# Layer with two seven-product feed-forwards and a linear-plus-latent attention mixer

A Trainium2 kernel in Tile, and a series of changes to it. Each change is traced through the code, then its result is given.

`ffn` runs 22 gate/up jobs and 12 down-projection jobs, nearly all of them as seven half-size products emitted by `seven`; the first `plain` jobs use ordinary block products. Each float32 operand is kept as a high and a low float32r part, and TensorE accumulates three partial products per pair in PSUM. Callbacks registered with `later` run when `seven` pops the list of their (job, step) key; for each pair of hidden tiles `sums` forms differences `ta` and `tb`, stores them or only their high halves to the DRAM tiles `ts`, and stores already split operands to `sp`. `feed` brings the down-projection operands back from `hid`, `ts` and `sp`, three windows of hidden pairs in turn. Tile derives semaphore waits from recorded reads and writes, while `_InOrder` keeps the instructions issued through one of its wrappers in code order.

## The inputs

The reference program's inputs, by name, type and shape:

~~~text
x: float32 [1, 1024, 1024]
p: float32 [1, 1, 1024, 256]
ffn1_norm: float32 [1, 1024]
ffn1_w_in: float32 [1, 1024, 5632]
ffn1_w_out: float32 [1, 2816, 1024]
mix_norm: float32 [1, 1024]
mix_w_in: float32 [1, 1024, 6872]
gla_alpha_w: float32 [1, 16, 512]
gla_alpha_b: float32 [1, 512]
gla_out_norm: float32 [1, 1024]
gla_w_out: float32 [1, 1024, 1024]
ckv_norm: float32 [1, 128]
dsa_w_out: float32 [1, 1024, 1024]
rel_bias: float32 [32, 8]
mix_w_out: float32 [1, 1024, 1024]
ffn2_norm: float32 [1, 1024]
ffn2_w_in: float32 [1, 1024, 5632]
ffn2_w_out: float32 [1, 2816, 1024]
ple_norm: float32 [1, 1024]
ple_w_gate: float32 [1, 1024, 1024]
ple_w_proj: float32 [1, 256, 1024]
final_norm: float32 [1024]
~~~

## The kernel

This version passes the check below. Parts that the changes do not touch are left out, as marked.

~~~python
import collections
import math
from contextlib import ExitStack
import numpy as np
import concourse.bass as bass
import concourse.tile as tile
from concourse import mybir
F32 = mybir.dt.float32
FR = mybir.dt.float32r
U8 = mybir.dt.uint8
I32 = mybir.dt.int32
AF = mybir.ActivationFunctionType
ALU = mybir.AluOpType
AX = mybir.AxisListType
NOSYNC = mybir.DependencyInfo(mybir.DependencyClass.NoSync, mybir.DependencyReason.DATA)
PSUM = bass.MemoryType.PSUM
DRAM = bass.MemoryType.DRAM
P = 128
T = 1024
KD = 8
NF = 22
KP = KD // 2
FP = NF // 2
WINDOWS = ((0, 4), (4, 8), (8, 11))
ORDER = (0, 1, 2, 3, 4, 5, 6, 7)
AHEAD = 4
EPS = 1e-6
TOPK_PACE = 7.0
LAT_SHARE = 0.99
H = 4
LEVELS = (1, 2, 4, 8, 16, 32, 64)
AH = 8
SCALE = 128.0 ** -0.5
LOW31 = 2 ** 31 - 1
TINY = 2.0 ** -126
SIGNED = 6
TOPK_ROUND = 5.0
FUTURE = -2.0e38
NEG = -1.0e30
SEVEN = (1, 5, 6, 3, 7, 2, 4)
BLOCKS = ((1, 1), (2, 1), (1, 2), (2, 2)), ((1, 1), (1, 2), (2, 1), (2, 2))
BANK = {1: 0, 6: 0, 7: 0, 4: 0, 5: 1, 3: 1, 2: 2}
G1, GM, G2, GP, GF, GO = (8 * i for i in range(6))
GAB, GCK, NG = 48, 52, 53
MISC, IQ, DKV, GQ, GK, GV, DQ, GR, GT = 0, 1, 5, 6, 10, 14, 22, 30, 38
def F(ap):
    return ap.bitcast(F32)
class Layer:
    def __init__(self, tc, a):
        self.tc, self.nc, self.a = tc, tc.nc, a
        self.pe = None
        self.te, self.ve, self.ac, self.pl = (_InOrder(tc, getattr(tc.nc, e)) for e in ("tensor", "vector", "scalar", "gpsimd"))
    def pool(self, name, bufs=1, side=None, space=None):
        kw = {}
        if space is not None:
            kw["space"] = space
        if space is not DRAM:
            kw["reuse_waits"] = "tile"
        if side is not None:
            kw["side"] = side
        cm = self.tc.tile_pool(name=name, bufs=bufs, **kw)
        return cm
    def unit(self, pool, tag, name, dtype=F32, bufs=None, shape=(P, T)):
        kw = {} if bufs is None else {"bufs": bufs}
        return pool.tile(list(shape), dtype, tag=tag, name=name, **kw)
    def banks(self, **tags):
        if self.pe is not None:
            self.pe.close()
        self.pe = ExitStack()
        self.pp = self.pe.enter_context(self.pool("ps" + "".join(tags), space=PSUM))
        self.tags = tags
        self.turn = {"d": 0, "s": 0}
    def psum(self, shape, dtype, tag=None, name=None):
        if tag in self.tags:
            return self.pp.tile(shape, dtype, tag=tag, name=name, bufs=self.tags[tag])
        more = {"d": "e", "s": "t"}[tag]
        own = {"d": 2, "s": 1}[tag]
        n = own + self.tags.get(more, 0)
        i = self.turn[tag]
        self.turn[tag] = (i + 1) % n
        if i < own:
            return self.pg.tile(shape, dtype, tag=tag, name=name, bufs=own)
        return self.pp.tile(shape, dtype, tag=more, name=name, bufs=self.tags[more])
    def raw(self, src, kt, small=None):
        if small is not None:
            raw = small.tile([P, kt * P], F32, tag="m", name="wr")
        else:
            raw = self.wp.tile([P, kt * P], F32, tag="wr", name="wr", bufs=4)
        self.nc.sync.dma_start(raw, src)
        return raw
    def weight(self, src, kt, small=None, ac=None, eng=None, raw=None):
# ... lines 92 to 94 left out
        if small is not None:
            wh, wl = (small.tile([P, kt * P], FR, tag="m", name=n) for n in ("wh", "wl"))
        else:
            wh, wl = (self.wp.tile([P, kt * P], FR, tag="w", name=n, bufs=5) for n in ("wh", "wl"))
# ... lines 99 to 101 left out
    def dense(self, src, kt, xs, w=None, halves=(0, 1), te=None, mid=None, order=None):
        te = te or self.nc.tensor
        wh, wl = w or self.weight(src, kt)
        ps = {h: self.psum([P, 512], F32, tag="d", name="pd") for h in halves}
        for i, k in enumerate(order or range(kt)):
            self.column(te, ps, (wh, wl), k, xs[k], i == 0, i == kt - 1)
            if mid is not None and i == kt - 3:
                next(mid, None)
        return [(slice(h * 512, h * 512 + 512), ps[h]) for h in halves]
    def column(self, te, ps, w, k, x, first, last):
        (wh, wl), (xh, xl) = w, x
        ks = slice(k * P, (k + 1) * P)
        for ww, moving in ((wh, (xh, xl)), (wl, (xh,))):
            for h in ps:
                for v in moving:
                    te.matmul(ps[h], ww[:, ks], v[:, h * 512:h * 512 + 512],
                              start=first and ww is wh and v is xh, stop=last and ww is wl)
    def split(self, src, pool, tag, gain=None, ac=None, eng=None):
        ac, eng = ac or self.nc.scalar, eng or self.nc.vector
        xh = pool.tile([P, T], FR, tag=tag, name="xh")
        xl = pool.tile([P, T], FR, tag=tag, name="xl")
# ... lines 123 to 129 left out
        return xh, xl
    def rfactor(self, ss, n, out, direct=True, c0=0, c1=8):
        for _ in self.rsteps(ss, n, out, self.nc.tensor, direct, c0, c1):
            pass
    def rsteps(self, ss, n, out, te, direct=True, c0=0, c1=8):
        nc = self.nc
        nb = c1 - c0
        r = self.rp.tile([P, 8], F32, tag="r8", name="r8", bufs=2)[:, :nb]
# ... lines 138 to 155 left out
        rt = self.rp.tile([P, P], F32, tag="rt", name="rt", bufs=1)
        nc.vector.tensor_copy(rt[:nb, :], pt[:nb, :P])
        row = self.dr.tile([nb, P], F32, name="d_r")
        nc.sync.dma_start(row, rt[:nb, :])
        w = row[:, :]
        nc.sync.dma_start(out[:, c0 * P:c1 * P], bass.AP(w.tensor, w.offset, [[0, P], [1, nb * P]]))
    def products(self, a, w, plain):
        jobs = [_Job(a[w + "i"][f], KP, f < plain) for f in range(NF)]
        for wi, (k0, k1) in enumerate(WINDOWS):
            jobs += [_Job(a[f"{w}o{wi}"][n], k1 - k0) for n in range(KP)]
        return jobs
    def start(self, jobs, between=None):
        self.jobs, self.plain = jobs, sum(j.plain for j in jobs)
        self.loaded, self.ready, self.todo = 0, [], collections.defaultdict(list)
        self.next = (0, 0)
        self.load7(between)
    def load7(self, between=None):
        if self.loaded < len(self.jobs):
            j = self.jobs[self.loaded]
            self.loaded += 1
            for r, row in ((1, (1, 1)), (0, (2, 1))) if between else ((0, (2, 1)), (1, (1, 1))):
                t = self.wp.tile([P, 1024], F32, tag="wr", name="wr", bufs=4)
# ... lines 178 to 183 left out
    def sums7(self, job, step, eng=None):
# ... lines 185 to 191 left out
        if p != 7:
            j.w[p] = self.wsp.tile([P, 512], F32, tag="ws", name="ws")[:, :j.n]
        (eng or self.pl).tensor_tensor(j.w[p], x, y, op=op)
    def headrest(self, src, n):
        w = self.wp.tile([P, 2, 512], FR, tag="w", name="w", bufs=5)
        self.ac.activation(w[:, 0, :n], src, AF.Copy)
        self.ve.tensor_tensor(w[:, 1, :n], src, F(w[:, 0, :n]), op=ALU.subtract)
        return w
    def split7(self):
        job, q = self.next
        if job < len(self.jobs):
            j = self.jobs[job]
            self.ready.append(self.headrest(j.blk[BLOCKS[job][q]] if j.plain else j.w[SEVEN[q]], j.n))
            self.next = (job, q + 1) if q < (3 if j.plain else 6) else (job + 1, 0)
    def seven(self, job):
        j, ps = self.jobs[job], {}
        for q, p in enumerate(SEVEN):
            at = BANK[p]
            new = at not in ps
            if new:
                ps[at] = self.psum([P, 512], F32, tag="d", name="pd")
            w = self.ready.pop(0)
            for i in range(j.n // P):
                x = j.ops[p][i]
                for ww, half in ((0, 0), (0, 1), (1, 0)):
                    self.te.matmul(ps[at], w[:, ww, i * P:(i + 1) * P], x[:, half * 512:half * 512 + 512],
                                   start=new and i == 0 and ww == 0 and half == 0,
                                   stop=(i + 1) * P == j.n and ww == 1, skip_group_check=True)
            j.done(p, ps[at])
            self.split7()
            step = q - 3 if job == self.plain else q
            if 0 <= step < 4:
                self.sums7(job + 1, step, self.ve if job in self.crowded else None)
            if step == 3:
                self.load7()
            for f in self.todo.pop((job, q), []):
                f()
            yield q
    def later(self, job, q, f):
        self.todo[job + q // 7, q % 7].append(f)
    def head(self, src, pool, tag, gain=None):
        o = pool.tile([P, T], FR, tag=tag, name="xo")
        if gain is None:
            self.ac.activation(o[:, :512], src, AF.Copy)
        else:
            self.ac.activation(o[:, :512], src, AF.Copy, scale=gain)
        return o
    def rest(self, o, src, gain=None):
        if gain is None:
            self.ve.tensor_tensor(o[:, 512:], src, F(o[:, :512]), op=ALU.subtract)
        else:
            self.ve.scalar_tensor_tensor(o[:, 512:], src, gain, F(o[:, :512]), op0=ALU.mult, op1=ALU.subtract)
    def part(self, src, pool, tag):
        o = self.head(src, pool, tag)
        self.rest(o, src)
        return o
    def ffn(self, x, square, R, rs, gain2, d, keep, pool, hp, xa, follow, beside=None):
        nc = self.nc
        plain = self.plain
        lo, hi = slice(0, 512), slice(512, 1024)
        self.crowded = [NF + w * KP - i for w in range(len(WINDOWS)) for i in (1, 0)]
        place = x.place
        def m(name="m"):
            return pool.tile([P, 512], F32, tag="m", name=name)
        if plain:
            self.split7()
            x.tile(0)
            self.split7()
            x.tile(1)
            self.split7()
            self.split7()
            for j in range(2, KD):
                x.tile(j)
# ... lines 265 to 269 left out
            self.load7()
            x.sums(5)
            x.scaled()
            x.bare(6)
# ... lines 274 to 276 left out
            for i in range(3):
                self.sums7(plain, i, self.ve)
            x.bare(7)
            x.bare(4)
        ops = [{p: [None] * (k1 - k0) for p in SEVEN} for k0, k1 in WINDOWS]
        H = [None] * KD
        hid, ts, sp = d["hid"], d["ts"], d["sp"]
        def apart(p, j):
            return p in (5, 6) and j < FP - 1
        def source(p, j):
            t, h = {1: (hid[2 * j], lo), 2: (hid[2 * j + 1], lo), 3: (hid[2 * j + 1], hi), 5: (ts[2 * j], lo),
                    4: (ts[2 * j], hi), 6: (ts[2 * j + 1], lo), 7: (ts[2 * j + 1], hi)}[p]
            return t[:, h]
        def dues(wi):
            k0, k1 = WINDOWS[wi]
            split = [not apart(p, j) for p in SEVEN for j in range(k0, k1)]
            n = sum(split)
            return [sum(sum(split[:c + 1]) <= min(n, -(-n * t // 12)) for c in range(len(split))) for t in range(14)]
        def feed(wi):
            k0, k1 = WINDOWS[wi]
            todo = [(p, i) for p in SEVEN for i in range(k1 - k0)]
            n, asked = len(todo), []
            def ask():
                while todo and sum(t is not None for t, _, _ in asked) < 6:
                    p, i = todo.pop(0)
                    t = None
                    if not apart(p, k0 + i):
                        t = m("b")
                        nc.sync.dma_start(t, source(p, k0 + i))
                    asked.append((t, p, i))
            ask()
            yield 0
            for c in range(n):
                ask()
                t, p, i = asked.pop(0)
                if t is None:
                    pl, tag = place(p)
                    ops[wi][p][i] = o = pl.tile([P, T], FR, tag=tag, name="xo")
                    nc.sync.dma_start(F(o), sp[2 * (k0 + i) + p - 5])
                else:
                    ops[wi][p][i] = self.part(t, *place(p))
                yield c + 1
        def bring(n):
            for j in (2 * n, 2 * n + 1):
                H[j] = hp.tile([P, T], F32, tag="h", name="hr")
                nc.sync.dma_start(H[j], (keep or self.a["xT"])[j])
        us = {}
        def sums(f, at=0):
            b1, b2 = us.pop(f - 1), us.pop(f)
            def store(p, src):
                if apart(p, f // 2):
                    xh, xl = (pool.tile([P, 512], FR, tag="m", name="m") for _ in range(2))
                    self.ac.activation(xh, src, AF.Copy)
                    self.ve.tensor_tensor(xl, src, F(xh), op=ALU.subtract)
                    for h, t in ((lo, xh), (hi, xl)):
                        nc.sync.dma_start(sp[2 * (f // 2) + p - 5][:, h], F(t))
            ta, tb = (hp.tile([P, T], F32, tag="h", name="ts") for _ in range(2))
            self.later(f + 1, at + 2, lambda: (
                self.ve.tensor_tensor(ta[:, lo], b1[:, hi], b1[:, lo], op=ALU.subtract),
                self.pl.tensor_tensor(tb[:, hi], b2[:, hi], b1[:, hi], op=ALU.subtract)))
            part = hi if apart(5, f // 2) else slice(0, T)
            self.later(f + 1, at + 3, lambda: store(5, ta[:, lo]))
            self.later(f + 1, at + 4, lambda: self.ve.tensor_tensor(tb[:, lo], b2[:, hi], ta[:, lo], op=ALU.subtract))
            self.later(f + 1, at + 5, lambda: (
                self.pl.tensor_tensor(ta[:, hi], b2[:, lo], tb[:, lo], op=ALU.subtract), store(6, tb[:, lo]),
                nc.sync.dma_start(ts[f - 1][:, part], ta[:, part]), nc.sync.dma_start(ts[f][:, part], tb[:, part])))
        def hidden(f):
            g = pool.tile([P, T], F32, tag="t", name="g")
            if f == 0:
                us[f] = pool.tile([P, T], F32, tag="t", name="u")
            tt = self.ve.tensor_tensor
            def times_r(t, h):
                (self.ve if f in self.crowded else self.pl).tensor_tensor(t, t, R[:, h], op=ALU.mult)
            def final(A):
                u = us[f]
                self.ve.scalar_tensor_tensor(u[:, lo], A, 0.5, g[:, lo], op0=ALU.mult, op1=ALU.mult)
                nc.sync.dma_start(hid[f], u)
                if f % 2:
                    sums(f)
            def done(p, ps):
                if p == 5 and f:
                    us[f] = hp.tile([P, T], F32, tag="h", name="u")
                u = us.get(f)
                if p in (1, 5, 6):
                    t, h = {1: (g, lo), 5: (u, hi), 6: (g, hi)}[p]
                    self.ac.activation(t[:, h], ps, AF.Copy)
                elif p == 7:
                    tt(u[:, hi], u[:, hi], ps, op=ALU.add)
                    self.ac.activation(g[:, hi], g[:, hi], AF.Silu)
                    times_r(g[:, hi], hi)
                elif p == 4:
                    self.ve.scalar_tensor_tensor(u[:, hi], u[:, hi], 0.5, g[:, hi], op0=ALU.mult, op1=ALU.mult)
                    self.ac.activation(g[:, lo], g[:, lo], AF.Silu)
                    times_r(g[:, lo], lo)
                    self.later(f + 1, 1, lambda: final(ps))
                else:
                    h = lo if p == 2 else hi
                    tt(g[:, h], g[:, h], ps, op=ALU.add)
                    tt(g[:, h], g[:, h], R[:, h], op=ALU.mult)
            def first(p, ps):
                if p == 3:
                    held.append(ps)
                    return
                if p == 7:
                    next(rs, None)
                    done(3, held.pop())
                done(p, ps)
            held = []
            return done if f or plain else first
        def added(n, begin):
            def done(p, ps):
                i, h = {1: (0, lo), 5: (1, hi), 6: (0, hi), 3: (0, hi), 7: (1, hi), 2: (0, lo), 4: (1, lo)}[p]
                if begin and p == 1:
                    for x in (2 * n, 2 * n + 1):
                        H[x] = hp.tile([P, T], F32, tag="h", name="hr")
                t = H[2 * n + i][:, h]
                if begin and p in (1, 5, 6, 4):
                    self.ac.activation(t, ps, AF.Copy)
                else:
                    self.ve.tensor_tensor(t, t, ps, op=ALU.add)
            return done
        def late(x, h):
            t = m()
            nc.sync.dma_start(t, (keep or self.a["xT"])[x][:, h])
            self.later(NF + 2, 2 * x + (h is hi), lambda: self.ve.tensor_tensor(H[x][:, h], H[x][:, h], t, op=ALU.add))
        for f in range(plain, NF):
            self.jobs[f].ops = x.xs
        for wi in range(len(WINDOWS)):
            for n in range(KP):
                j = self.jobs[NF + wi * KP + n]
                j.ops, j.done = ops[wi], added(n, wi == 0 and n == 0)
        pps, ws = [], []
        def matmuls(f, kp, i, a, h, first, last):
            w, o, ps = ws[f][a + 1, i + 1], x.alone[2 * kp + i, h], pps[f][a, h]
            ks = slice(kp * P, (kp + 1) * P)
            for ww, v in ((0, 0), (0, 512), (1, 0)):
                self.te.matmul(ps, w[:, ww, ks], o[:, v:v + 512], start=first and ww == 0 and v == 0,
                               stop=last and ww == 1)
        def evacuate(f):
            g = pool.tile([P, T], F32, tag="t", name="g")
            u = us[f] = (pool.tile([P, T], F32, tag="t", name="u") if f + 1 < plain else
                         hp.tile([P, T], F32, tag="h", name="u"))
            for a, t in enumerate((g, u)):
                for h in (lo, hi):
                    self.ve.tensor_tensor(t[:, h], pps[f][a, h.start], R[:, h], op=ALU.mult)
            self.ac.activation(g, g, AF.Silu)
            self.ve.scalar_tensor_tensor(u, u, 0.5, g, op0=ALU.mult, op1=ALU.mult)
            nc.sync.dma_start(hid[f], u)
            if f % 2:
                sums(f, 3)
        if plain:
            pps.append({(a, h): self.psum([P, 512], F32, tag="d", name="pd") for a in range(2) for h in (0, 512)})
            ws.append({b: self.ready.pop(0) for b in BLOCKS[0]})
            for kp in range(KP):
                for a, i in ((a, i) for a in range(2) for i in range(2)) if kp == KP - 1 else \
                        ((a, i) for i in range(2) for a in range(2)):
                    for h in (0, 512):
                        matmuls(0, kp, i, a, h, kp == 0 and i == 0, kp == KP - 1 and i == 1)
            pps.append({})
            ws.append({b: self.ready.pop(0) for b in BLOCKS[1]})
            for a, h in ((0, 0), (0, 512), (1, 0), (1, 512)):
                if (a, h) == (1, 0):
                    next(rs, None)
                elif (a, h) == (0, 512):
                    next(rs)
                    x.heads(6)
                    x.rests(6)
                elif (a, h) == (1, 512):
                    evacuate(0)
                pps[1][a, h] = self.psum([P, 512], F32, tag="d", name="pd")
                for kp in range(KP):
                    for i in range(2):
                        matmuls(1, kp, i, a, h, kp == 0 and i == 0, kp == KP - 1 and i == 1)
            for _ in range(3):
                self.split7()
            self.sums7(plain, 3, self.ve)
            self.split7()
            self.later(plain, 0, lambda: (x.heads(7), x.rests(7)))
            self.later(plain, 1, lambda: (x.heads(4), x.rests(4, (0, 1))))
            self.later(plain, 2, lambda: (x.rests(4, (2, 3))))
            self.later(plain, 4, lambda: evacuate(1))
        else:
            end = KD - 1
            self.later(0, 0, lambda: (x.tile(end, (0,)), x.bare(7, (KP - 1,))))
            self.later(0, 1, lambda: (x.heads(7), x.rests(7), x.tile(end, (1,))))
            self.later(0, 2, lambda: (next(rs), x.bare(4, (KP - 1,)), x.heads(4)))
            self.later(0, 3, lambda: x.rests(4))
        feeds, made, turn = None, 0, 0
        follow, raws, xn = list(follow), [], None
        for job in range(plain, len(self.jobs)):
            if job < NF:
                self.jobs[job].done = hidden(job)
            out = job - NF
            last = job == len(self.jobs) - 1
            if out + 1 in (0, KP, 2 * KP):
                wi = (out + 1) // KP
                made, turn = 0, 0
                total, freed = 7 * (WINDOWS[wi][1] - WINDOWS[wi][0]), self.jobs[job].n // P
                due = dues(wi)
            if out == 2 * KP:
                square, Rn, rsn = self.squares(pool)
                xn = [None] * KD
            def take(*js):
                for j in js:
                    xn[j] = self.split(H[j], xa, "x", gain2 + j, self.ac, self.ve)
            for q in self.seven(job):
                if feeds is not None and out + 1 not in (-1, KP - 1, 2 * KP - 1):
                    turn += 1
                    while made < min(total, due[turn], freed * turn):
                        made = next(feeds)
                    if made == total:
                        feeds = None
                if out + 2 in (0, KP, 2 * KP) and q == 5:
                    feeds = feed((out + 2) // KP)
                    next(feeds)
                if 0 <= out < KP - 1 and q == 2:
                    bring(out + 1)
                if out == 1 and q in (3, 5):
                    for h in (lo, hi):
                        late(q // 4, h)
                if out > 2 * KP and q in (2, 4):
                    j = 2 * (out - 2 * KP - 1) + (q == 4)
                    square(j, H[j])
                    if j < 2:
                        take(j)
                if last:
                    if q < len(follow):
                        raws.append(self.raw(follow[q], KD))
                    if q in (4, 6) and raws:
                        self.first.append(self.weight(None, KD, ac=self.ac, eng=self.ve, raw=raws.pop(0)))
                    take(*{0: (2,), 3: (3, 4), 5: (5,), 6: (6, 7)}.get(q, ()))
                    if q == 2 and beside is not None:
                        beside()
        for j in (KD - 2, KD - 1):
            square(j, H[j])
        return H, xn, Rn, rsn
    def squares(self, tpool):
        ss = self.unit(self.rp, "ss", "ss", bufs=1)
        R = self.unit(self.rp, "R", "R", bufs=1)
        def square(j, h, tpool=tpool):
            if j == 0:
                self.ac.activation(ss, h, AF.Square)
            else:
                sq = self.unit(tpool, "t", "sq")
                self.ac.activation(sq, h, AF.Square)
                self.ve.tensor_tensor(ss, ss, sq, op=ALU.add)
        return square, R, self.rsteps(ss, T, R, self.te)
    def run(self):
# ... lines 525 to 528 left out
        self.pg = es.enter_context(self.pool("psg", space=PSUM))
        self.dr = dr = es.enter_context(self.pool("dr", space=DRAM))
        self.weng = nc.vector
        d = {}
        for nm, n in (("h", 8), ("q", 4), ("k", 4), ("v", 8), ("sgr", 8), ("dq", 8), ("gate", 16),
                      ("og", 16), ("od", 16), ("hid", NF), ("h2", KD)):
            d[nm] = [dr.tile([P, T], F32, name=f"d_{nm}{i}") for i in range(n)]
        d["sp"] = [dr.tile([P, T], F32, name=f"d_sp{i}") for i in range(2 * (FP - 1))]
        d["ts"] = [dr.tile([P, T], F32, name=f"d_ts{i}") for i in range(NF)]
        d["dkv"] = dr.tile([P, T], F32, name="d_dkv")
        d["bias"] = dr.tile([P, AH, 256], F32, name="d_bias")
        d["rel"] = dr.tile([AH, 384], F32, name="d_rel")
# ... lines 541 to 548 left out
        self.gains = cp.tile([P, NG], F32, name="gains")
# ... lines 550 to 552 left out
        def load(j):
            hj = self.unit(hp, "h", f"h{j}")
            nc.sync.dma_start(hj, a["xT"][j])
            hs.append(hj)
        self.start(self.products(a, "w1", 2), [lambda: load(0), lambda: load(1)])
        for j in range(2, KD):
            load(j)
        self.load7()
        self.ident = cp.tile([P, P], F32, name="ident")
        nc.sync.dma_start(self.ident, a["consts"][:, 0:128])
        self.ones = cp.tile([P, P], F32, name="ones")
        nc.vector.memset(self.ones, 1.0)
        self.mhalf = cp.tile([P, 16], F32, name="mhalf")
# ... lines 566 to 600 left out
        def begin():
            self.start(self.products(a, "w2", 0))
            for i in (0, 1, 3, 2):
                self.sums7(0, i, self.ve)
# ... lines 605 to 619 left out
        def embedding():
            for j in range(2):
                pj = self.unit(fp, "t", "pj")
                nc.sync.dma_start(pj, a["pT"][j])
                pxs.append(self.split(pj, fp, "xb"))
# ... lines 625 to 629 left out
            def gate(n):
                return self.dense(a["wpg"][n], KD, xs, halves=(half,))[0][1]
            def proj(n, te=None):
                return self.dense(None, 2, pxs, w=self.weight(a["wpp"][n], 2, fp), halves=(half,), te=te)[0][1]
# ... lines 634 to 690 left out
    def mixer_in(self, xs, R, d, mk, mv):
# ... lines 692 to 694 left out
        cm = mk.tile([P, P], F32, name="cm")
        nc.sync.dma_start(cm, a["consts"][:, 256:384])
        self.m1 = mk.tile([P, 256], F32, name="m1")
# ... lines 698 to 702 left out
        def proj(i, **kw):
            return self.dense(wm[i], KD, xs, **kw)
# ... lines 705 to 708 left out
        self.misc = misc = mi.tile([P, T], F32, name="misc")
        for hs, pm in first[0]:
            nc.vector.tensor_tensor(misc[:, hs], pm, R[:, hs], op=ALU.mult)
        zero = mv.tile([P, T], F32, tag="ev", name="zero", bufs=2)
        nc.vector.memset(zero, 0.0)
        kst = mx.tile([P, T], FR, name="kst")
        kz0 = mx.tile([P, T], FR, name="kz0")
        kz1 = mx.tile([P, T], FR, name="kz1")
        klo = mx.tile([P, T], FR, tag="rl", name="klo", bufs=2)
# ... lines 718 to 725 left out
        iw = mx.tile([P, 8, 8], F32, name="iw")
        sc = [None, None] + [mk.tile([P, (b + 1) * P], F32, name=f"sc{b}") for b in range(2, 8)]
        self.sc = sc
        def index_query(n):
            q = mv.tile([P, T], F32, tag="ev", name="iq", bufs=2)
            for hs, pq in proj(IQ + n) if n else first[1]:
                nc.vector.tensor_tensor(q[:, hs], pq, R[:, hs], op=ALU.mult)
            qh = [mx.tile([P, T], FR, tag="qh", name="qh", bufs=4) for _ in range(2)]
            ql = mx.tile([P, T], FR, tag="ql", name="ql", bufs=2)
# ... lines 735 to 741 left out
        def index_score(n, qh, ql):
            for b in range(2, 8):
                nk = (b + 1) * P
                bs = slice(b * P, (b + 1) * P)
                for i in range(2):
# ... lines 747 to 755 left out
                    r = mx.tile([P, T], F32, tag="rl", name="relu", bufs=2)
# ... lines 757 to 774 left out
        dkv = mv.tile([P, T], F32, tag="ev", name="dkv", bufs=2)
# ... lines 776 to 790 left out
        for t, _ in enumerate(self.project(todo, xs, R, mv)):
            while spent < TOPK_PACE * (t + 1):
                got = next(rounds, None)
                if got is None:
                    break
                spent += got
            if t < 24 and t % 6 == 5:
                while next(gla):
                    pass
        for _ in rounds:
            pass
        eg.close()
    def topk(self, sc, cm, mv):
        nc = self.nc
        bl = range(2, 8)
        by_sign = range(SIGNED, 8)
        def small(name, dtype=F32):
            return mv.tile([P, 6], dtype, name=f"k_{name}")
        key, cand, flip, inc = (small(n, I32) for n in ("key", "cand", "flip", "inc"))
        t, s, thr, nil = small("t"), small("s"), small("thr"), small("nil", I32)
        yes = small("yes", U8)
        junk = [mv.tile([P, T], U8, name=f"k_junk{i}") for i in range(2)]
        for b in bl:
            nc.vector.tensor_tensor(sc[b][:, b * P:], sc[b][:, b * P:], cm, op=ALU.add)
            nc.vector.memset(thr[:, b - 2:b - 1], 510.5 - (b + 1) * P if b in by_sign else 256.0)
        nc.vector.memset(key, 0)
        nc.vector.memset(nil, 0)
        nc.vector.memset(t, 0.0)
        ti = t.bitcast(I32)
        ve = _InOrder(self.tc, nc.vector)
        def count(bit, signed):
            blocks = by_sign if signed else range(2, SIGNED)
            c = slice(blocks[0] - 2, blocks[-1] - 1)
            if bit < 31:
                ve.tensor_scalar(cand[:, c], key[:, c], 1 << bit, None, op0=ALU.bitwise_or)
                ve.tensor_tensor(ti[:, c], cand[:, c], flip[:, c], op=ALU.bitwise_xor)
            for b in blocks:
                x, n = slice(b - 2, b - 1), (b + 1) * P
                if signed:
                    nc.scalar.activation(junk[1][:, :n], sc[b], AF.Sign, bias=t[:, x], accum_out=s[:, x])
                else:
                    ve.tensor_scalar(junk[0][:, :n], sc[b], t[:, x], None, op0=ALU.is_ge, op1=ALU.add,
                                     accum_out=s[:, x])
        def update(bit, signed):
            c = slice(SIGNED - 2, 6) if signed else slice(0, SIGNED - 2)
            ve.tensor_tensor(t[:, c], s[:, c], thr[:, c], op=ALU.is_ge)
            ve.tensor_scalar(inc[:, c], t[:, c], -2.0 ** 31 if bit == 31 else 2.0 ** bit, None, op0=ALU.mult)
            ve.tensor_tensor(key[:, c], key[:, c], inc[:, c], op=ALU.bitwise_or)
            if bit == 31:
                ve.tensor_scalar(flip[:, c], key[:, c], 31, None, op0=ALU.arith_shift_right)
                ve.tensor_scalar(flip[:, c], flip[:, c], LOW31, None, op0=ALU.bitwise_xor)
                ve.tensor_scalar(flip[:, c], flip[:, c], LOW31 if signed else -2 ** 31, None,
                                 op0=ALU.bitwise_and if signed else ALU.bitwise_or)
        count(31, True)
        for bit in range(31, -1, -1):
            count(bit, False)
            update(bit, False)
            update(bit, True)
            if bit:
                count(bit - 1, True)
            yield TOPK_ROUND
        c = slice(SIGNED - 2, 6)
        nc.vector.tensor_scalar(flip[:, c], flip[:, c], -2 ** 31, None, op0=ALU.bitwise_xor)
        junk = junk[0]
        lo, up = small("lo", I32), small("up", I32)
        nc.vector.tensor_scalar(lo, key, 0xffff, None, op0=ALU.bitwise_and)
        nc.vector.tensor_scalar(up, key, 16, None, op0=ALU.logical_shift_right)
        nc.vector.tensor_scalar(lo, lo, 1, None, op0=ALU.add)
        nc.vector.tensor_scalar(cand, lo, 16, None, op0=ALU.logical_shift_right)
        nc.vector.tensor_tensor(up, up, cand, op=ALU.add)
        nc.vector.tensor_scalar(lo, lo, 0xffff, None, op0=ALU.bitwise_and)
        nc.vector.tensor_scalar(up, up, 16, None, op0=ALU.logical_shift_left)
        nc.vector.tensor_tensor(cand, lo, up, op=ALU.bitwise_or)
        v, nx = small("v"), small("nx")
        for o, k in ((v, key), (nx, cand)):
            nc.vector.tensor_tensor(o.bitcast(I32), k, flip, op=ALU.bitwise_xor)
            nc.vector.tensor_scalar(t, o, -1.0, None, op0=ALU.mult)
            nc.vector.tensor_tensor(t, t, o, op=ALU.max)
            nc.vector.tensor_scalar(yes, t, TINY, None, op0=ALU.is_lt)
            nc.vector.copy_predicated(o.bitcast(I32), yes, nil)
        yield 2.0
        need = small("need")
        for b in bl:
            n, c = (b + 1) * P, slice(b - 2, b - 1)
            nc.vector.tensor_scalar(junk[:, :n], sc[b], nx[:, c], None, op0=ALU.is_ge, op1=ALU.add,
                                    accum_out=s[:, c])
            yield n / 900
        nc.vector.tensor_scalar(yes, s, 256.0, None, op0=ALU.is_ge)
        nc.vector.copy_predicated(v, yes, nx)
        for b in bl:
            n, c = (b + 1) * P, slice(b - 2, b - 1)
            le = junk[:, :n]
            eq, cum = (mv.tile([P, T], F32, tag="ev", name=nm, bufs=2)[:, :n] for nm in ("eq", "cum"))
# ... lines 884 to 891 left out
    def project(self, todo, xs, R, mv):
        nc = self.nc
        for w, dst, kind in todo:
            z = mv.tile([P, T], F32, tag="ev", name="z", bufs=2)
# ... lines 896 to 904 left out
    def gla(self, d, gp):
        nc, a = self.nc, self.a
        c8 = "p (c t) -> p c t"
        lm = gp.tile([P, len(LEVELS), 64], U8, name="lm")
        lf = gp.tile([P, len(LEVELS) * 64], F32, tag="A", name="lf", bufs=1)
        nc.sync.dma_start(lf, a["consts"][:, 1024:])
        nc.vector.tensor_copy(lm, lf.rearrange("p (l t) -> p l t", t=64))
        aw = gp.tile([P, H * P], F32, name="aw")
        nc.sync.dma_start(aw, a["alpha_w"])
        BUFS = {"e": 3, "X": 2, "o": 2}
        def u(tag, shape=(P, T), dtype=F32):
            return gp.tile(list(shape), dtype, tag=tag, name=f"g_{tag}", bufs=BUFS.get(tag, 1))
        def quarters(n=P):
            for g in range(2):
                yield slice(g * 4, g * 4 + 4), self.psum([P, 4, n], F32, tag="s", name="pq"), range(4 * g, 4 * g + 4)
        for h in range(H):
# ... lines 921 to 938 left out
            V = u("V", shape=(P, 8, 256))
# ... lines 940 to 947 left out
            A = u("A", shape=(P, 8, P))
# ... lines 949 to 954 left out
            for li, m in enumerate(LEVELS):
                nn = T // (2 * m)
                v3 = lambda t: t.rearrange("p (n j) -> p n j", j=2 * m)
                E, X = u("e"), u("X")
# ... lines 959 to 977 left out
            dec = gp.tile([P, 8], F32, tag="dec", name="dec", bufs=2)
# ... lines 979 to 993 left out
            S = u("S", shape=(P, 8, 256))
# ... lines 995 to 1038 left out
    def latent(self, d, mk, at):
        nc, a = self.nc, self.a
        BUFS = {"l": 5, "pt": 4, "q": 4, "ct": 2}
        def u(tag, shape=(P, T), dtype=F32):
            return at.tile(list(shape), dtype, tag=tag, name=f"a_{tag}", bufs=BUFS.get(tag, 1))
# ... lines 1044 to 1047 left out
        J = u("l")[:, :P]
# ... lines 1049 to 1054 left out
        X = u("pt", shape=(P, 4, 256))
# ... lines 1056 to 1075 left out
        ckh = at.tile([P, 8, P], FR, name="ckh")
        ckl = at.tile([P, 8, P], FR, name="ckl")
# ... lines 1078 to 1086 left out
        for pair in range(AH // 2):
            qs = []
            bias = at.tile([P, 2, 256], F32, tag="bias", name="bias", bufs=2)
# ... lines 1090 to 1094 left out
            for b in range(8):
# ... lines 1096 to 1099 left out
                for i in range(2):
# ... lines 1101 to 1110 left out
                    nm = at.tile([P, 256], F32, tag="nm", name="nm", bufs=4)
# ... lines 1112 to 1115 left out
                    st = at.tile([P, 6], F32, tag="st", name="st", bufs=4)
# ... lines 1117 to 1158 left out
                oh = at.tile([P, 256], FR, tag="oh", name="oh", bufs=2)
                ol = at.tile([P, 256], FR, tag="ol", name="ol", bufs=2)
# ... lines 1161 to 1167 left out
    def reload(self, src, pool):
        nc = self.nc
        xs = []
        for j in range(KD):
            xh = pool.tile([P, T], FR, tag="x", name="xh")
            xl = pool.tile([P, T], FR, tag="x", name="xl")
            nc.sync.dma_start(F(xh), src[2 * j])
            nc.sync.dma_start(F(xl), src[2 * j + 1])
            xs.append((xh, xl))
        return xs
    def mixer_out(self, d, mg, xp, yp, hp, x, square, begin):
# ... lines 1179 to 1181 left out
        for n in range(KD):
            g = mg.tile([P, T], F32, tag="t", name="g")
            nc.sync.dma_start(g, d["gate"][n])
            y = hp.tile([P, T], F32, tag="h", name=f"y{n}")
# ... lines 1186 to 1189 left out
        for n in range(KD):
            g = mg.tile([P, T], F32, tag="t", name="g")
# ... lines 1192 to 1198 left out
        for n in range(KD):
# ... lines 1200 to 1203 left out
            h = hs[n] = hp.tile([P, T], F32, tag="h", name=f"hm{n}")
            nc.sync.dma_start(h, d["h"][n])
            pss = self.dense(a["wmo"][n], KD, xs, w=w)
            if n == KD - 2:
                w = self.weight(None, KD, raw=raws[1])
                self.split7()
            def add(n=n, h=h, pss=pss):
                for h_, py in pss:
                    self.ve.tensor_tensor(h[:, h_], py, h[:, h_], op=ALU.add)
                nc.sync.dma_start(d["h2"][n], h)
# ... lines 1214 to 1216 left out
            x.tile(n)
# ... lines 1218 to 1224 left out
class _InOrder:
    def __init__(self, tc, eng):
        self.tc, self.eng, self.last = tc, eng, None
    def __getattr__(self, name):
        def call(*args, **kw):
            ins = getattr(self.eng, name)(*args, **kw)
            if self.last is not None:
                self.tc.add_manual_dep(ins.ins, self.last, NOSYNC, reason="program order")
            self.last = ins.ins.name
            return ins
        return call
class _Job:
    def __init__(self, src, kps, plain=False):
        self.src, self.n, self.blk, self.plain = src, kps * P, {}, plain
class _Halves:
    def __init__(self, pool):
        self.pool, self.half = pool, None
    def tile(self, shape, dtype, tag, name):
        if self.half is None:
            t = self.pool.tile([P, T], dtype, tag="t", name=name)
            t, self.half = t[:, :512], t[:, 512:]
        else:
            t, self.half = self.half, None
        return t
class _Operands:
    def __init__(self, layer, hs, gain, plain, place):
        self.k, self.hs, self.plain, self.place = layer, hs, plain, place
        self.xs = {p: [None] * KP for p in SEVEN}
        self.alone, self.at = {}, {}
        self.gains = [layer.gains[:, gain + j:gain + j + 1] for j in range(KD)]
    def tile(self, j, which=(0, 1, 2)):
        lo, hi = slice(0, 512), slice(512, 1024)
        k, h, g = self.k, self.hs[j], self.gains[j]
        two = ([(1, lo)] + [(0, hi)] * self.plain) if j % 2 == 0 else [(3, hi), (2, lo)]
        two = [t for i, t in enumerate(two) if i in which]
        os = [k.head(h[:, c], *self.place(p), g) for p, c in two]
        for (p, c), o in zip(two, os):
            k.rest(o, h[:, c], g)
            self.alone[j, c.start] = o
            if p:
                self.xs[p][j // 2] = o
    def scaled(self, kps=range(KP)):
        for c in (slice(0, 512), slice(512, 1024)):
            for kp in kps:
                t = self.hs[2 * kp][:, c]
                self.k.ac.activation(t, t, AF.Copy, scale=self.gains[2 * kp])
    def sums(self, p, kps=range(KP)):
        self.bare(p, kps)
        self.heads(p, kps)
        if p != 4:
            self.rests(p, kps)
    def bare(self, p, kps=range(KP)):
        lo, hi = slice(0, 512), slice(512, 1024)
        for kp in kps:
            y1, y2 = self.hs[2 * kp], self.hs[2 * kp + 1]
            if p == 5:
                self.at[p, kp] = o = y1[:, lo]
                self.k.ve.tensor_tensor(o, y1[:, hi], o, op=ALU.subtract)
            else:
                self.at[p, kp] = o = {6: y1[:, lo], 7: y1[:, hi], 4: y2[:, lo]}[p]
                self.k.ve.scalar_tensor_tensor(o, y2[:, lo] if p == 4 else y2[:, hi], self.gains[2 * kp + 1],
                                               y1[:, hi] if p == 7 else y1[:, lo], op0=ALU.mult, op1=ALU.subtract)
    def heads(self, p, kps=range(KP)):
        for kp in kps:
            self.xs[p][kp] = self.k.head(self.at[p, kp], *self.place(p), self.gains[2 * kp] if p == 5 else None)
    def rests(self, p, kps=range(KP)):
        for kp in kps:
            self.k.rest(self.xs[p][kp], self.at[p, kp], self.gains[2 * kp] if p == 5 else None)
class _Tagged:
    def __init__(self, pool, bufs):
        self.p, self.b = pool, bufs
    def tile(self, shape, dtype, tag=None, name=None, bufs=None):
        return self.p.tile(shape, dtype, tag=tag, name=name, bufs=bufs or self.b.get(tag, 1))
def _bucket(dist):
    d = np.maximum(dist, 0)
    ratio = np.maximum(d, 1).astype(np.float32) / np.float32(16)
    large = 16 + (np.log(ratio) / np.float32(math.log(8.0)) * np.float32(16)).astype(np.int32)
    return np.where(d < 16, d, np.minimum(large, 31))
# ... lines 1303 to 1318 left out
def _tiles(w, n):
    kt = w.shape[0] // P
    return np.ascontiguousarray(w.reshape(kt, P, n, P).transpose(2, 1, 0, 3).reshape(n, P, kt * P))
def _blocks(w, kp, n, pairs):
    w = w.reshape(kp, 2, P, 2, n, P) if pairs == "far" else w.reshape(kp, 2, P, n, 2, P).transpose(0, 1, 2, 4, 3, 5)
    w = w.transpose(4, 3, 2, 1, 0, 5)[:, ::-1]
    return np.ascontiguousarray(w).reshape(n, 2, P, 2 * kp * P)
def _cols(v):
    return v.reshape(-1, P).T
# ... lines 1328 to 1356 left out
def kernel(**inputs):
# ... lines 1358 to 1361 left out
    aps = {n: nc.dram_tensor(n, v.shape, mybir.dt.from_np(v.dtype), kind="ExternalInput").ap()
           for n, v in arrays.items()}
    aps["out"] = nc.dram_tensor("out", (KD, P, T), F32, kind="ExternalOutput").ap()
# ... lines 1365 to 1370 left out
~~~

## The check

Each version is built for the chip and then run in the instruction-level simulator with its race detector on. The run must end, and the outputs must be finite and agree with the reference within bounds. A version can fail by a data race (a PSUM bank conflict among them), a semaphore race, a deadlock, NaN or inf, wrong values, a read of memory that it has not written, or a refusal by the build. The simulator fills memory that was never written with NaN and refuses most reads of bytes that still belong to an earlier tile. Tile gives a tile its slot at its first write; tiles of one tag take their slots in the order in which the code first writes them, while other ready work may be reordered; a deadlock over slots is found when the kernel is built.

## Change 1, to the kernel above

~~~diff
--- before.py
+++ after.py
@@ -33,7 +33,7 @@
 SCALE = 128.0 ** -0.5
 LOW31 = 2 ** 31 - 1
 TINY = 2.0 ** -126
-SIGNED = 6
+SIGNED = 5
 TOPK_ROUND = 5.0
 FUTURE = -2.0e38
 NEG = -1.0e30
@@ -282,7 +282,7 @@
         H = [None] * KD
         hid, ts, sp = d["hid"], d["ts"], d["sp"]
         def apart(p, j):
-            return p in (5, 6) and j < FP - 1
+            return p == 5 and j < FP - 1 or p == 6 and WINDOWS[0][1] <= j < FP - 1
         def source(p, j):
             t, h = {1: (hid[2 * j], lo), 2: (hid[2 * j + 1], lo), 3: (hid[2 * j + 1], hi), 5: (ts[2 * j], lo),
                     4: (ts[2 * j], hi), 6: (ts[2 * j + 1], lo), 7: (ts[2 * j + 1], hi)}[p]
@@ -818,36 +818,28 @@
         nc.vector.memset(t, 0.0)
         ti = t.bitcast(I32)
         ve = _InOrder(self.tc, nc.vector)
-        def count(bit, signed):
-            blocks = by_sign if signed else range(2, SIGNED)
-            c = slice(blocks[0] - 2, blocks[-1] - 1)
-            if bit < 31:
-                ve.tensor_scalar(cand[:, c], key[:, c], 1 << bit, None, op0=ALU.bitwise_or)
-                ve.tensor_tensor(ti[:, c], cand[:, c], flip[:, c], op=ALU.bitwise_xor)
-            for b in blocks:
+        def count():
+            for b in by_sign:
                 x, n = slice(b - 2, b - 1), (b + 1) * P
-                if signed:
-                    nc.scalar.activation(junk[1][:, :n], sc[b], AF.Sign, bias=t[:, x], accum_out=s[:, x])
-                else:
-                    ve.tensor_scalar(junk[0][:, :n], sc[b], t[:, x], None, op0=ALU.is_ge, op1=ALU.add,
-                                     accum_out=s[:, x])
-        def update(bit, signed):
-            c = slice(SIGNED - 2, 6) if signed else slice(0, SIGNED - 2)
-            ve.tensor_tensor(t[:, c], s[:, c], thr[:, c], op=ALU.is_ge)
-            ve.tensor_scalar(inc[:, c], t[:, c], -2.0 ** 31 if bit == 31 else 2.0 ** bit, None, op0=ALU.mult)
-            ve.tensor_tensor(key[:, c], key[:, c], inc[:, c], op=ALU.bitwise_or)
-            if bit == 31:
-                ve.tensor_scalar(flip[:, c], key[:, c], 31, None, op0=ALU.arith_shift_right)
-                ve.tensor_scalar(flip[:, c], flip[:, c], LOW31, None, op0=ALU.bitwise_xor)
-                ve.tensor_scalar(flip[:, c], flip[:, c], LOW31 if signed else -2 ** 31, None,
-                                 op0=ALU.bitwise_and if signed else ALU.bitwise_or)
-        count(31, True)
-        for bit in range(31, -1, -1):
-            count(bit, False)
-            update(bit, False)
-            update(bit, True)
-            if bit:
-                count(bit - 1, True)
+                nc.scalar.activation(junk[1][:, :n], sc[b], AF.Sign, bias=t[:, x], accum_out=s[:, x])
+            for b in range(2, SIGNED):
+                x, n = slice(b - 2, b - 1), (b + 1) * P
+                ve.tensor_scalar(junk[0][:, :n], sc[b], t[:, x], None, op0=ALU.is_ge, op1=ALU.add, accum_out=s[:, x])
+        count()
+        ve.tensor_tensor(t, s, thr, op=ALU.is_ge)
+        ve.tensor_scalar(inc, t, -2.0 ** 31, None, op0=ALU.mult)
+        ve.tensor_tensor(key, key, inc, op=ALU.bitwise_or)
+        ve.tensor_scalar(flip, key, 31, None, op0=ALU.arith_shift_right)
+        ve.tensor_scalar(flip, flip, LOW31, None, op0=ALU.bitwise_xor)
+        for c, by, op in ((slice(0, SIGNED - 2), -2 ** 31, ALU.bitwise_or), (slice(SIGNED - 2, 6), LOW31, ALU.bitwise_and)):
+            ve.tensor_scalar(flip[:, c], flip[:, c], by, None, op0=op)
+        yield TOPK_ROUND
+        for bit in range(30, -1, -1):
+            ve.tensor_scalar(cand, key, 1 << bit, None, op0=ALU.bitwise_or)
+            ve.tensor_tensor(ti, cand, flip, op=ALU.bitwise_xor)
+            count()
+            ve.tensor_tensor(yes, s, thr, op=ALU.is_ge)
+            ve.copy_predicated(key, yes, cand)
             yield TOPK_ROUND
         c = slice(SIGNED - 2, 6)
         nc.vector.tensor_scalar(flip[:, c], flip[:, c], -2 ** 31, None, op0=ALU.bitwise_xor)
~~~

The change moves block 5 to the Sign count, merges the two `topk` searches into one using `copy_predicated`, and drops p=6 of the first window from `apart`. Two things are to be checked: whether `key` gains the right bit in all six columns each round, and whether the half of `ts` that `feed` reads for p=6 is among those `part` stores.

`count()` writes `s` for blocks 5 to 7 by Sign and for blocks 2 to 4 by `is_ge`, so all six columns are fresh in each round. `cand` is `key` with one more bit, `yes` is `s >= thr`, and `copy_predicated(key, yes, cand)` keeps that bit exactly where the threshold is met. Bit 31 still goes through `inc`, and the two `flip` slices meet at column `SIGNED - 2` = 3. The search holds.

The new `apart(6, j)` is true only for j = 4 to 9, while `apart(5, j)` is true for j = 0 to 9. In window 0, `feed` therefore takes p=6 through `source`, whose entry is `6: (ts[2 * j + 1], lo)`; for i=0 that is the low half of `ts[1]`.

Its only writer is `sums(1)`. There `part = hi if apart(5, f // 2) else slice(0, T)` evaluates `apart(5, 0)`, so `part` is `hi`, and `store(6, tb[:, lo])` does nothing because `apart(6, 0)` is false. `tb[:, lo]` never reaches DRAM, and the DMA reads 128 × 512 elements that were never written: NaN.

Verdict: it produces NaN or inf.

Result: the version produced NaN or inf.

~~~text
NonfiniteError: d_ts1_202 has 65536 nan elements, 100%
~~~

## Change 2, to the kernel above

~~~diff
--- before.py
+++ after.py
@@ -331,13 +331,13 @@
                     for h, t in ((lo, xh), (hi, xl)):
                         nc.sync.dma_start(sp[2 * (f // 2) + p - 5][:, h], F(t))
             ta, tb = (hp.tile([P, T], F32, tag="h", name="ts") for _ in range(2))
-            self.later(f + 1, at + 2, lambda: (
+            self.later(f + 1, 2, lambda: (
                 self.ve.tensor_tensor(ta[:, lo], b1[:, hi], b1[:, lo], op=ALU.subtract),
                 self.pl.tensor_tensor(tb[:, hi], b2[:, hi], b1[:, hi], op=ALU.subtract)))
-            part = hi if apart(5, f // 2) else slice(0, T)
-            self.later(f + 1, at + 3, lambda: store(5, ta[:, lo]))
-            self.later(f + 1, at + 4, lambda: self.ve.tensor_tensor(tb[:, lo], b2[:, hi], ta[:, lo], op=ALU.subtract))
-            self.later(f + 1, at + 5, lambda: (
+            part = hi if apart(5, f // 2) and f > 1 else slice(0, T)
+            self.later(f + 1, 3, lambda: store(5, ta[:, lo]))
+            self.later(f + 1, 4, lambda: self.ve.tensor_tensor(tb[:, lo], b2[:, hi], ta[:, lo], op=ALU.subtract))
+            self.later(f + 1, 5, lambda: (
                 self.pl.tensor_tensor(ta[:, hi], b2[:, lo], tb[:, lo], op=ALU.subtract), store(6, tb[:, lo]),
                 nc.sync.dma_start(ts[f - 1][:, part], ta[:, part]), nc.sync.dma_start(ts[f][:, part], tb[:, part])))
         def hidden(f):
@@ -423,7 +423,7 @@
             self.ve.scalar_tensor_tensor(u, u, 0.5, g, op0=ALU.mult, op1=ALU.mult)
             nc.sync.dma_start(hid[f], u)
             if f % 2:
-                sums(f, 3)
+                sums(f, 1)
         if plain:
             pps.append({(a, h): self.psum([P, 512], F32, tag="d", name="pd") for a in range(2) for h in (0, 512)})
             ws.append({b: self.ready.pop(0) for b in BLOCKS[0]})
@@ -453,8 +453,7 @@
             self.split7()
             self.later(plain, 0, lambda: (x.heads(7), x.rests(7)))
             self.later(plain, 1, lambda: (x.heads(4), x.rests(4, (0, 1))))
-            self.later(plain, 2, lambda: (x.rests(4, (2, 3))))
-            self.later(plain, 4, lambda: evacuate(1))
+            self.later(plain, 2, lambda: (x.rests(4, (2, 3)), evacuate(1)))
         else:
             end = KD - 1
             self.later(0, 0, lambda: (x.tile(end, (0,)), x.bare(7, (KP - 1,))))
~~~

The change runs `evacuate(1)` at step 2, fixes the callbacks of `sums` at steps 2 to 5 whatever `at` is, and stores whole `ts` tiles for the first pair. Two things are to be checked: whether every callback `sums(1, 1)` registers goes into a `todo` list that is still to be popped, and whether `feed` reads only halves of `ts` that `part` covers.

`evacuate(1)` is called from the callback list of key (2, 2). `seven` obtained that list with `self.todo.pop((job, q), [])` before calling anything in it. Inside, `sums(1, 1)` runs `self.later(f + 1, 2, ...)`, which creates a new list under key (2, 2). Job 2 never returns to step 2, so the instructions that write `ta[:, lo]` and `tb[:, hi]` are never emitted. The callbacks for steps 3, 4 and 5 do run.

Step 3 calls `store(5, ta[:, lo])`, and `apart(5, 0)` is true, so `self.ac.activation(xh, src, AF.Copy)` reads `ta[:, lo]`. This is the first such read: the subtraction into `xl` needs `xh`, and the step-4 subtraction follows it on VectorE. `ta` sits in a reused slot of tag `"h"`, and its low half still belongs to an earlier tile there, so the simulator refuses the read. A chip would compute with stale data.

The second place holds: `part` covers whole tiles for f=1 and f=21 and `hi` otherwise, while `feed` takes p=5 and p=6 of pairs 0 to 9 from `sp`.

Verdict: it reads memory that it has not written, or goes out of bounds.

Result: the version read memory that it had not written, or went out of bounds.

~~~text
RuntimeError: Attempt to read data for sbuf tensor ts_757 (id: 92) accessed memory that's potentially conflicting with
  - h6_259 (line 1296, 
~~~

## Change 3, to the kernel above

~~~diff
--- before.py
+++ after.py
@@ -297,7 +297,7 @@
             todo = [(p, i) for p in SEVEN for i in range(k1 - k0)]
             n, asked = len(todo), []
             def ask():
-                while todo and sum(t is not None for t, _, _ in asked) < 6:
+                while todo and len(asked) < 6:
                     p, i = todo.pop(0)
                     t = None
                     if not apart(p, k0 + i):
@@ -331,13 +331,13 @@
                     for h, t in ((lo, xh), (hi, xl)):
                         nc.sync.dma_start(sp[2 * (f // 2) + p - 5][:, h], F(t))
             ta, tb = (hp.tile([P, T], F32, tag="h", name="ts") for _ in range(2))
-            self.later(f + 1, at + 2, lambda: (
+            self.later(f + 1, 2, lambda: (
                 self.ve.tensor_tensor(ta[:, lo], b1[:, hi], b1[:, lo], op=ALU.subtract),
                 self.pl.tensor_tensor(tb[:, hi], b2[:, hi], b1[:, hi], op=ALU.subtract)))
             part = hi if apart(5, f // 2) else slice(0, T)
-            self.later(f + 1, at + 3, lambda: store(5, ta[:, lo]))
-            self.later(f + 1, at + 4, lambda: self.ve.tensor_tensor(tb[:, lo], b2[:, hi], ta[:, lo], op=ALU.subtract))
-            self.later(f + 1, at + 5, lambda: (
+            self.later(f + 1, 3, lambda: store(5, ta[:, lo]))
+            self.later(f + 1, 4, lambda: self.ve.tensor_tensor(tb[:, lo], b2[:, hi], ta[:, lo], op=ALU.subtract))
+            self.later(f + 1, 5, lambda: (
                 self.pl.tensor_tensor(ta[:, hi], b2[:, lo], tb[:, lo], op=ALU.subtract), store(6, tb[:, lo]),
                 nc.sync.dma_start(ts[f - 1][:, part], ta[:, part]), nc.sync.dma_start(ts[f][:, part], tb[:, part])))
         def hidden(f):
@@ -423,7 +423,7 @@
             self.ve.scalar_tensor_tensor(u, u, 0.5, g, op0=ALU.mult, op1=ALU.mult)
             nc.sync.dma_start(hid[f], u)
             if f % 2:
-                sums(f, 3)
+                sums(f, 1)
         if plain:
             pps.append({(a, h): self.psum([P, 512], F32, tag="d", name="pd") for a in range(2) for h in (0, 512)})
             ws.append({b: self.ready.pop(0) for b in BLOCKS[0]})
@@ -453,8 +453,7 @@
             self.split7()
             self.later(plain, 0, lambda: (x.heads(7), x.rests(7)))
             self.later(plain, 1, lambda: (x.heads(4), x.rests(4, (0, 1))))
-            self.later(plain, 2, lambda: (x.rests(4, (2, 3))))
-            self.later(plain, 4, lambda: evacuate(1))
+            self.later(plain, 2, lambda: (x.rests(4, (2, 3)), evacuate(1)))
         else:
             end = KD - 1
             self.later(0, 0, lambda: (x.tile(end, (0,)), x.bare(7, (KP - 1,))))
~~~

The change caps `asked` at six entries of any kind, runs `evacuate(1)` at step 2, and fixes the callbacks of `sums` at steps 2 to 5. Two things are to be checked: whether `asked` holds an entry whenever `feed` pops one, and whether the step-2 callback that writes `ta[:, lo]` and `tb[:, hi]` is registered before `seven` pops that step for every pair.

At iteration c of `feed`, c entries have been popped and n − c ≥ 1 remain in `asked` and `todo` together. `ask()` runs just before the pop and moves an entry across whenever `asked` is empty, so the pop always finds one.

For f ≥ 3, `final` runs at step 1 and registers step 2 in time. For f=1, `evacuate(1)` runs inside the list of key (2, 2), already removed by `self.todo.pop((job, q), [])`. `self.later(f + 1, 2, ...)` fills a new list that nobody pops, so `ta[:, lo]` and `tb[:, hi]` have no writer.

At step 5, `nc.sync.dma_start(ts[f][:, part], tb[:, part])` has `part` equal to `hi` and reads exactly `tb[:, hi]`. With no write to depend on, Tile gives it no wait on the compute engines and may schedule it early. Its tag `"h"` slot was filled by a load DMA on the same SP queue; the Trainium skill's page "DMA: Bandwidth & Descriptors" says the same queue does not order a read behind an earlier write. That is a race. `store(5, ta[:, lo])` reads unwritten bytes too, but `_InOrder` holds it behind the work of `evacuate(1)`.

Verdict: it fails with a data race.

Result: the version failed with a data race.

~~~text
RaceCondition: Single-core race (core 0)
READ(ts_758) without proper synchronization with prior op WRITE(h4_255) that updates DMAHW7_49 to 16, but this READ only waited on DMAHW7_49 >= 0. Both are SDMA packets (numbered per (queue, engine) ring, over the whole run, in the order their producers registered them): prior is packets on HWDGE queue of SP (qSPDynamicHW) engines 0,1,2,3,4,5,6,7,8,9,10,11,12,13,14,15 (#7 on engine 0); current is packets on HWDGE queue of SP (qSPDynamicHW) engines 0,1,2,3,4,5,6,7,8,9,10,11,12,13,14,15 (#14 on engine 0): same ring (engine 0), but no packet from #7 up to (not including) #14 carries DMB, and a bi [cut]
[cut]
~~~

## Change 4, to the kernel above

~~~diff
--- before.py
+++ after.py
@@ -297,7 +297,7 @@
             todo = [(p, i) for p in SEVEN for i in range(k1 - k0)]
             n, asked = len(todo), []
             def ask():
-                while todo and sum(t is not None for t, _, _ in asked) < 6:
+                while todo and len(asked) < 6:
                     p, i = todo.pop(0)
                     t = None
                     if not apart(p, k0 + i):
@@ -335,9 +335,9 @@
                 self.ve.tensor_tensor(ta[:, lo], b1[:, hi], b1[:, lo], op=ALU.subtract),
                 self.pl.tensor_tensor(tb[:, hi], b2[:, hi], b1[:, hi], op=ALU.subtract)))
             part = hi if apart(5, f // 2) else slice(0, T)
-            self.later(f + 1, at + 3, lambda: store(5, ta[:, lo]))
-            self.later(f + 1, at + 4, lambda: self.ve.tensor_tensor(tb[:, lo], b2[:, hi], ta[:, lo], op=ALU.subtract))
-            self.later(f + 1, at + 5, lambda: (
+            self.later(f + 1, 3, lambda: store(5, ta[:, lo]))
+            self.later(f + 1, 4, lambda: self.ve.tensor_tensor(tb[:, lo], b2[:, hi], ta[:, lo], op=ALU.subtract))
+            self.later(f + 1, 5, lambda: (
                 self.pl.tensor_tensor(ta[:, hi], b2[:, lo], tb[:, lo], op=ALU.subtract), store(6, tb[:, lo]),
                 nc.sync.dma_start(ts[f - 1][:, part], ta[:, part]), nc.sync.dma_start(ts[f][:, part], tb[:, part])))
         def hidden(f):
@@ -423,7 +423,7 @@
             self.ve.scalar_tensor_tensor(u, u, 0.5, g, op0=ALU.mult, op1=ALU.mult)
             nc.sync.dma_start(hid[f], u)
             if f % 2:
-                sums(f, 3)
+                sums(f, 1)
         if plain:
             pps.append({(a, h): self.psum([P, 512], F32, tag="d", name="pd") for a in range(2) for h in (0, 512)})
             ws.append({b: self.ready.pop(0) for b in BLOCKS[0]})
@@ -453,8 +453,7 @@
             self.split7()
             self.later(plain, 0, lambda: (x.heads(7), x.rests(7)))
             self.later(plain, 1, lambda: (x.heads(4), x.rests(4, (0, 1))))
-            self.later(plain, 2, lambda: (x.rests(4, (2, 3))))
-            self.later(plain, 4, lambda: evacuate(1))
+            self.later(plain, 2, lambda: (x.rests(4, (2, 3)), evacuate(1)))
         else:
             end = KD - 1
             self.later(0, 0, lambda: (x.tile(end, (0,)), x.bare(7, (KP - 1,))))
~~~

The change caps `asked` at six entries of any kind, runs `evacuate(1)` at step 2, and fixes all callbacks of `sums` but the first, which stays at `at + 2`. Two things are to be checked: whether `ta[:, lo]` is written before `store(5, ta[:, lo])` when both fall on step 3, and whether `feed` still makes each operand before `seven` uses it.

`evacuate(1)` runs from key (2, 2) and calls `sums(1, 1)`. Its first registration is `at + 2` = step 3, its second the fixed step 3, so both enter the list of (2, 3), which is still to be popped. `later` appends and `seven` calls in list order: the subtraction into `ta[:, lo]` is emitted before `store(5, ta[:, lo])`, and Tile records that write for the read. Step 4 then writes `tb[:, lo]`, and step 5 writes `ta[:, hi]` and stores. Every other pair has `at` = 0 and uses steps 2, 3, 4, 5, registered at step 1.

In `feed`, each iteration calls `ask()` before `asked.pop(0)`; with n − c ≥ 1 entries left, one is always there, in the order of `todo`. The cap changes only how early a DMA is requested. How many operands are made is set by `due` and `freed * turn`, which the cap does not touch: in window 0, `due[7]` = 20 by the end of job 21, covering five products of job 22. Turn 12, after step 4, reaches `due[12]` = 28, before steps 5 and 6 need 24 and 28. Window 2 reaches its 21 at turn 12 too.

Verdict: it passes the check.

Result: the version passed the check.

## Change 5, on top of change 4

~~~diff
--- before.py
+++ after.py
@@ -300,7 +300,7 @@
                 while todo and len(asked) < 6:
                     p, i = todo.pop(0)
                     t = None
-                    if not apart(p, k0 + i):
+                    if wi or p not in (5, 6):
                         t = m("b")
                         nc.sync.dma_start(t, source(p, k0 + i))
                     asked.append((t, p, i))
@@ -312,7 +312,7 @@
                 if t is None:
                     pl, tag = place(p)
                     ops[wi][p][i] = o = pl.tile([P, T], FR, tag=tag, name="xo")
-                    nc.sync.dma_start(F(o), sp[2 * (k0 + i) + p - 5])
+                    nc.sync.dma_start(F(o), sp[2 * i + p - 5])
                 else:
                     ops[wi][p][i] = self.part(t, *place(p))
                 yield c + 1
@@ -335,9 +335,9 @@
                 self.ve.tensor_tensor(ta[:, lo], b1[:, hi], b1[:, lo], op=ALU.subtract),
                 self.pl.tensor_tensor(tb[:, hi], b2[:, hi], b1[:, hi], op=ALU.subtract)))
             part = hi if apart(5, f // 2) else slice(0, T)
-            self.later(f + 1, 3, lambda: store(5, ta[:, lo]))
-            self.later(f + 1, 4, lambda: self.ve.tensor_tensor(tb[:, lo], b2[:, hi], ta[:, lo], op=ALU.subtract))
-            self.later(f + 1, 5, lambda: (
+            self.later(f + 1, at + 3, lambda: store(5, ta[:, lo]))
+            self.later(f + 1, at + 4, lambda: self.ve.tensor_tensor(tb[:, lo], b2[:, hi], ta[:, lo], op=ALU.subtract))
+            self.later(f + 1, at + 5, lambda: (
                 self.pl.tensor_tensor(ta[:, hi], b2[:, lo], tb[:, lo], op=ALU.subtract), store(6, tb[:, lo]),
                 nc.sync.dma_start(ts[f - 1][:, part], ta[:, part]), nc.sync.dma_start(ts[f][:, part], tb[:, part])))
         def hidden(f):
~~~

The change makes `feed` take p=5 and p=6 from `sp` in the first window only and from `ts` afterwards, and puts `at` back into the later steps of `sums`. Two things are to be checked: whether the low halves of `ts` that later windows read are stored under `part`, and whether the callbacks of `sums(1, 1)` run in dependency order at their new steps.

`feed(1)` is opened in job 24 at step 5, where `out + 2` equals `KP`. Its first `ask()` requests six entries: p=1 with i = 0 to 3, then p=5 with i = 0 and 1. With wi=1 the test `wi or p not in (5, 6)` is true, so p=5, i=0 goes through `source(5, 4)`, which is `(ts[2 * j], lo)`: the low half of `ts[8]`.

That tile is written by `sums(9)`. There `f // 2` is 4, `apart(5, 4)` is true because 4 < `FP - 1` = 10, and so `part` is `hi`; only `ta[:, hi]` is stored to `ts[8]`. `store(5, ta[:, lo])` puts the low half into `sp[8]`, which `feed` no longer reads. The DMA therefore fetches 128 × 512 elements that were never written, which are NaN. The low half of `ts[9]`, for p=6, has the same gap, but is requested later.

The callbacks hold: `sums(1, 1)`, called at step 2 of job 2, registers steps 3, 4, 5, 6, and each reads only halves written at earlier steps or earlier in its own step. Window 0 has `k0` = 0, so `sp[2 * i + p - 5]` names the stored entries there.

Verdict: it produces NaN or inf.

Result: the version produced NaN or inf.

~~~text
NonfiniteError: d_ts8_209 has 65536 nan elements, 100%
~~~
